# A change to a kernel

A Trainium2 kernel in Tile. Each change is traced through the code before it is run; then its result is given, and at the end why.

## The inputs

From the reference program:

~~~python
D_MODEL = 1024
BATCH = 1
SEQ = 1024
DEPTH = 1
DEC_BATCH = 8
DEC_SEQ = 1
PAST_LEN = 2048
PAGE_SIZE = 128
MIX_WIDTH = 2 * D_MODEL
SSD_WIDTH = MIX_WIDTH // 2
SSD_HEAD_DIM = 64
SSD_HEADS = SSD_WIDTH // SSD_HEAD_DIM
SSD_GROUPS = 4
SSD_HEADS_PER_GROUP = SSD_HEADS // SSD_GROUPS
SSD_STATE = 128
SSD_CHUNK = 128
CONV_W = 4
CONV_DIM = SSD_WIDTH + 2 * SSD_GROUPS * SSD_STATE
ATT_WIDTH = MIX_WIDTH // 4
ATT_HEAD_DIM = 64
ATT_HEADS = ATT_WIDTH // ATT_HEAD_DIM
DILATED_PAIRS = ((128, 1), (512, 4), (2048, 16))
MAX_WINDOW = 2048
ATT_BLOCK = 128
ROPE_THETA = 500000.0
ROPE_DIM = ATT_HEAD_DIM // 4
MEM_LEN = 256
CROSS_WIDTH = MIX_WIDTH // 4
CROSS_HEADS = 4
CROSS_HEAD_DIM = CROSS_WIDTH // CROSS_HEADS
NORM_EPS = 1e-6
N_IN = 2 * SSD_WIDTH + 2 * SSD_GROUPS * SSD_STATE + SSD_HEADS + 4 * ATT_WIDTH + 2 * CROSS_WIDTH
kernel_name = 'hymba_ssd_dilated_swa_memxattn_step'
F32 = jnp.float32
~~~

The reference program's inputs, by name, type and shape:

~~~text
x_prompt: float32 [1, 1024, 1024]
x_sample: float32 [8, 1, 1024]
mem_prompt: float32 [1, 256, 1024]
cache_win_k: float32 [1, 8, 2048, 8, 64]
cache_win_v: float32 [1, 8, 2048, 8, 64]
cache_mem_k: float32 [1, 8, 256, 4, 128]
cache_mem_v: float32 [1, 8, 256, 4, 128]
state_conv: float32 [1, 8, 3, 2048]
state_ssm: float32 [1, 8, 16, 64, 128]
pos_sample: int32 [8, 1]
ln_g: float32 [1, 1024]
w_in: float32 [1, 1024, 6160]
conv_w: float32 [1, 4, 2048]
conv_b: float32 [1, 2048]
dt_bias: float32 [1, 16]
a_log: float32 [1, 16]
d_skip: float32 [1, 16]
ssd_norm_g: float32 [1, 1024]
mem_norm_g: float32 [1, 1024]
w_mem_kv: float32 [1, 1024, 1024]
w_out: float32 [1, 2048, 1024]
final_norm_g: float32 [1024]
~~~

## The kernel

This version passes the check below. Parts that the changes do not touch are left out, as marked.

~~~python
import math
from collections import deque
from contextlib import ExitStack
import numpy as np
import concourse.bass as bass
import concourse.tile as tile
from concourse import mybir
from concourse._compat import with_exitstack
F32 = mybir.dt.float32
F32R = mybir.dt.float32r
I32 = mybir.dt.int32
AF = mybir.ActivationFunctionType
ALU = mybir.AluOpType
AX = mybir.AxisListType
PSUM = bass.MemoryType.PSUM
DRAM = bass.MemoryType.DRAM
P = 128
D = 1024
S = 1024
NB = 8
NT = S // P
KT = D // P
TOK = S + NB
CH = TOK // 3
EPS = 1e-6
BIG = 1.0e30
HUGE = 3.0e38
C_Z, C_X, C_B, C_C, C_DT = 0, 1024, 2048, 2560, 3072
C_Q, C_K, C_V, C_GA, C_QC, C_GC = 3088, 3600, 4112, 4624, 5136, 5648
@with_exitstack
def hybrid_step(ctx: ExitStack, tc: tile.TileContext, i, o):
    nc = tc.nc
    PE, ACT, DVE, POOL, SP = nc.tensor, nc.scalar, nc.vector, nc.gpsimd, nc.sync
    const = ctx.enter_context(tc.tile_pool(name="const", bufs=1))
    dram = ctx.enter_context(tc.tile_pool(name="dram", bufs=1, space=DRAM))
    phase = {}
    def psum_phase(name, **bufs):
        if phase:
            phase["guard"].__exit__(None, None, None)
        phase["guard"] = tc.tile_pool(name="psum" + name, bufs=1, space=PSUM, reuse_waits="tile")
        phase["pool"], phase["bufs"] = phase["guard"].__enter__(), bufs
    def bank(tag, name):
        return phase["pool"].tile([P, 512], F32, tag=tag, name=name, bufs=phase["bufs"][tag])
    psum_phase("A", acc=2, sc=2, tp=2, o=2)
    def load(name, shape, dt=F32, src=None, pool=const):
        t = pool.tile(shape, dt, tag=name, name=name)
        late(SP.dma_start(t, i[name] if src is None else src))
        return t
    hold = []
    def late(ins):
        if hold:
            after(hold[0], ins)
    def as32(ap):
        return ap.bitcast(F32)
    def split(h, l, src, hi=ACT, lo=POOL, mid=None):
        if hi is ACT:
            ACT.copy(h, src)
        else:
            hi.tensor_copy(h, src)
        lo.tensor_tensor(l, src, as32(h), op=ALU.subtract)
    ident = const.tile([P, P], F32, tag="ident", name="ident")
    identr = const.tile([P, P], F32R, tag="identr", name="identr")
    nhalf = const.tile([P, 1], F32, tag="nhalf", name="nhalf")
    POOL.memset(nhalf, -0.5)
    def rstd(out, ss, n, scale, eps):
        POOL.tensor_scalar(out, ss, scale, eps, op0=ALU.mult, op1=ALU.add)
        POOL.tensor_tensor(out, out, nhalf[:n], op=ALU.pow)
    guards = {}
    def open_pool(name, side="left"):
        guards[name] = tc.tile_pool(name=name, bufs=1, side=side, reuse_waits="tile")
        return guards[name].__enter__()
    def close_pool(*names):
        for name in names:
            guards.pop(name).__exit__(None, None, None)
# ... lines 75 to 77 left out
    def add(name, prepare, work, bar=False):
        fill.append([name, prepare, work, None, bar])
    def spend(ns):
        now[0] += ns
        for b in list(background):
            if now[0] >= b[0]:
                wait = next(b[1], None)
                if wait is None:
                    background.remove(b)
                else:
                    b[0] = now[0] + wait
    def ahead(most=2):
        for n, x in enumerate(list(fill)[:most]):
            if x[3] is None and not (n and fill[0][4] and fill[0][0] != "weights"):
                x[3] = (x[1](),)
    def step():
        while item or fill:
            if not item:
                ahead()
                x = fill.popleft()
                item.append((x[0], x[2](*x[3])))
            ns = next(item[0][1], None)
            if ns is not None:
                spend(ns)
                return ns
            finished.add(item.pop()[0])
        return 0
    def until(name):
        while name not in finished:
            if not step():
                assert name in finished, name
    def drain():
        while step():
            pass
    def drive(main, ratio):
        owed = 0.0
        for ns in main:
            owed += -ns if ns < 0 else ns * ratio
            if ns > 0:
                spend(ns)
            while owed > 0:
                ns = step()
                if not ns:
                    owed = 0.0
                owed -= ns
    def later(ns, work):
        background.append([now[0] + ns, work])
    def settle():
        while background:
            b = min(background)
            now[0] = max(now[0], b[0])
            spend(0)
    def product():
        return next(x for x in reversed(nc.cur_bb.bb.instructions) if x.engine == mybir.EngineType.PE)
    def after(product, ins):
        sync = mybir.DependencyInfo(mybir.DependencyClass.Sync, mybir.DependencyReason.DATA)
        tc.add_manual_dep(ins.ins, product.name, sync, reason="pace")
    small = ctx.enter_context(tc.tile_pool(name="small", bufs=1))
    sm_ = lambda shape, tag: small.tile(shape, F32, tag=tag, name=tag)
# ... lines 137 to 139 left out
    cat_d = dram.tile([2, NT, P, 8, P], F32, tag="cat_d", name="cat_d")
    z_d = dram.tile([8, P, S], F32, tag="z_d", name="z_d")
    w2_ = open_pool("w2", "right")
    hp_ = open_pool("hpool", "right")
    hTh = hp_.tile([P, KT, TOK], F32R, tag="hTh", name="hTh")
    hTl = hp_.tile([P, KT, TOK], F32R, tag="hTl", name="hTl")
# ... lines 146 to 149 left out
    def wpiece(name, src, n, start=None):
        if name in ("k3", "v2", "v3"):
            raw = xp_.tile([P, D], F32, tag="x", name="raw_" + name, bufs=2).rearrange("p (k n) -> p k n", k=2)
        elif name in ("q2", "q3"):
            raw = xp_.tile([P, 4, 512], F32, tag="mth" if name == "q2" else "mtl", name="raw_" + name)[:, :2]
        else:
            raw = wp_.tile([P, 2, 512], F32, tag="raw", name="raw_" + name, bufs=2)
# ... lines 157 to 160 left out
        h = wp_.tile([P, 2, 512], F32R, tag="wh", name="wh_" + name, bufs=5)
        l = wp_.tile([P, 2, 512], F32R, tag="wl", name="wl_" + name, bufs=5)
        split(h[:, :, :n], l[:, :, :n], raw[:, :, :n], lo=DVE)
        return h, l
    def wslot(name, cols, start=None, pieces=range(4)):
        out = []
        for j in pieces:
            off, src = 0, []
            for c0, n in cols:
                src.append((i["w_in"][256 * j:256 * j + 256, c0:c0 + n], off))
                off += n
            out.append(wpiece(f"{name}{j}", src, off, start))
        return out
    def tok_major(ps, slot, xh, xl, n=512, middle=None):
        for kt in range(KT):
            if kt == KT // 2 and middle:
                middle()
            wh, wl = (t[:, kt % 2, :n] for t in slot[kt // 2])
            PE.matmul(ps, lhsT=xh(kt), rhs=wh, start=(kt == 0), stop=False)
            PE.matmul(ps, lhsT=xh(kt), rhs=wl, start=False, stop=(kt == KT - 1 and not xl))
            if xl:
                PE.matmul(ps, lhsT=xl(kt), rhs=wh, start=False, stop=(kt == KT - 1))
            spend(640.0 if xl else 427.0)
    low = [DVE]
    def fslot(name, c0, n=P, w=None, start=None):
        raw = w2_.tile([P, KT, P], F32, tag="fraw", name="raw_" + name, bufs=2)[:, :, :n]
        load = SP.dma_start(raw, (i["w_in"] if w is None else w)[:, c0:c0 + n].rearrange("(k p) n -> p k n", p=P))
        if start:
            after(start, load)
        h = w2_.tile([P, KT, P], F32R, tag="fwh", name="wh_" + name, bufs=2)[:, :, :n]
        l = w2_.tile([P, KT, P], F32R, tag="fwl", name="wl_" + name, bufs=2)[:, :, :n]
        split(h, l, raw, lo=low[0])
        return h, l
    q_d = dram.tile([S, 512], F32, tag="q_d", name="q_d")
    def gain(name, pool):
        t = pool.tile([P, D], F32, tag="gain", name=name)
        SP.dma_start(t, i[name].unsqueeze(0).to_broadcast([P, D]))
        return t
    def norm_T(pool, name, src, n, g, dh, dl):
        x = pool.tile([P, D], F32, tag="x", name="x_" + name, bufs=2)[:n]
        SP.dma_start(x, src)
        sq = pool.tile([P, D], F32, tag="xsq", name="xsq_" + name)[:n]
        ss = pool.tile([P, 1], F32, tag="ss", name="ss_" + name, bufs=2)[:n]
        ACT.activation(sq, x, AF.Square, accum_out=ss)
        rs = pool.tile([P, 1], F32, tag="rs", name="rs_" + name, bufs=2)[:n]
# ... lines 206 to 216 left out
    def gain_of(name):
        def get():
            if name not in gains:
                gains[name] = gain(name, xp_)
            return gains[name]
        return get
    norms = {}
    def norm_start(T):
        if T in range(NT + 1):
            cs = slice(T * P, T * P + P) if T < NT else slice(S, TOK)
            src = i["x_prompt"][cs] if T < NT else i["x_sample"]
            high, low = (hTh[:, :, cs], hTl[:, :, cs]) if T < NT else (hTs[:, :, :NB], hTs[:, :, NB:])
            norms[T] = norm_T(xp_, f"{T}", src, cs.stop - cs.start, gain_of("ln_g"), high, low)
        elif T in ("m0", "m1"):
            ms = slice(int(T[1]) * P, int(T[1]) * P + P)
            norms[T] = norm_T(xp_, T, i["mem_prompt"][ms], P, gain_of("mem_norm_g"), mth[:, :, ms], mtl[:, :, ms])
        if T in norms:
            next(norms[T])
    def norm_end(T):
        for _ in norms.pop(T, ()):
            pass
    hTs = xc_.tile([P, KT, 2 * NB], F32R, tag="hTs", name="hTs")
# ... lines 239 to 246 left out
    def rope(out, x, n, c, s, eng):
        t = xp_.tile([P, 4, 8, 8], F32, tag="ropet", name="ropet")[:n]
        cb, sb = (v.unsqueeze(1).to_broadcast([n, 8, 8]) for v in (c, s))
        x1, x2 = x[:, :, 0:8], x[:, :, 8:16]
        eng.tensor_tensor(t[:, 0], x1, cb, op=ALU.mult)
        eng.tensor_tensor(t[:, 1], x2, sb, op=ALU.mult)
        eng.tensor_tensor(t[:, 2], x2, cb, op=ALU.mult)
        eng.tensor_tensor(t[:, 3], x1, sb, op=ALU.mult)
        eng.tensor_tensor(out[:, :, 0:8], t[:, 0], t[:, 1], op=ALU.subtract)
        eng.tensor_tensor(out[:, :, 8:16], t[:, 2], t[:, 3], op=ALU.add)
    def feature_tile(name, c0, done, m=P, lead=0):
        def work(wh, wl):
            for c in range(3):
                cs = slice(c * CH - (lead if c else 0), (c + 1) * CH)
                ps = bank("acc", f"{name}_{c}")[:m, :cs.stop - cs.start]
                for kt in range(KT):
                    PE.matmul(ps, lhsT=wh[:, kt], rhs=hTh[:, kt, cs], start=(kt == 0), stop=False)
                    PE.matmul(ps, lhsT=wl[:, kt], rhs=hTh[:, kt, cs], start=False, stop=False)
                    PE.matmul(ps, lhsT=wh[:, kt], rhs=hTl[:, kt, cs], start=False, stop=(kt == KT - 1))
                    if kt == KT - 1:
                        done(ps, c, cs)
                    yield 437.0
        add(name, lambda: fslot(name, c0, m), lambda slot: work(*slot))
    def gate(acc, key, kt, gs, name):
        def done(ps, c, cs):
            t = gp_.tile([P, CH], F32, tag="gt", name=f"gt_{name}{c}", bufs=2)
            g = gp_.tile([P, CH], F32, tag="gg", name=f"gg_{name}{c}", bufs=3)
# ... lines 274 to 284 left out
    def z_tile(f):
        zs_ = []
        def done(ps, c, cs):
            if c == 0:
                zs_.append(gp_.tile([P, S], F32, tag="z", name=f"z{f}"))
            z = zs_[0]
            t = gp_.tile([P, CH], F32, tag="gt", name=f"tz{f}{c}", bufs=2)
            ACT.activation(t, ps, AF.Tanh, scale=0.5)
            n = min(cs.stop, S) - cs.start
            DVE.scalar_tensor_tensor(z[:, cs.start:cs.start + n], t[:, :n], 1.0, ps[:, :n], op0=ALU.add, op1=ALU.mult)
            if n < CH:
                DVE.scalar_tensor_tensor(zs[:, f], t[:, n:], 1.0, ps[:, n:], op0=ALU.add, op1=ALU.mult)
                SP.dma_start(z_d[f], z)
        feature_tile(f"z{f}", C_Z + P * f, done)
    def sample_attention(b_, name, H, sets, q_rows, rows_k, rows_v, scale, new, out):
        hd, R = 512 // H, NB * H
        t_ = lambda shape, tag, bufs=1: b_.tile(shape, F32, tag=tag, name=tag + name, bufs=bufs)
        wide = lambda tag, bufs: b_.tile([P, 512], F32, tag=tag, name=tag + name, bufs=bufs)
# ... lines 303 to 313 left out
        W = sets * P + (NB if new else 0)
# ... lines 315 to 362 left out
        def load_v(n):
            if n < len(order):
                g, s_, c = order[n]
                tiles[n] = wide("kt", 5)
                SP.dma_start(tiles[n], rows_v(4 * g + c, s_))
# ... lines 368 to 397 left out
    CS = 128 ** -0.5
# ... lines 399 to 401 left out
    def sample_cross(b_):
        qc_d = dram.tile([NB, 512], F32, tag="qc_d", name="qc_d")
        tp = bank("tp", "qcT")
        for c in range(4):
            PE.transpose(tp[:NB, c * P:(c + 1) * P], qcs[:, c], ident)
        qcr = b_.tile([NB, 512], F32, tag="qcr", name="qcr")
        DVE.tensor_copy(qcr, tp[:NB])
        SP.dma_start(qc_d, qcr)
        mem = lambda a: lambda b, s_: a[b, s_ * P:(s_ + 1) * P]
        yield from sample_attention(b_, "m", 4, 2, qc_d, mem(ck), mem(cv), CS, None, oXs)
    def samples():
        yield from sample_attention(sa_, "w", 8, 3, qs_d, win(wk), win(wv), 0.125, (o["win_k_s"], o["win_v_s"], 3.0), oAs)
        while "qc3" not in finished:
            yield 1000.0
        yield from sample_cross(sa_)
    qs_d = dram.tile([NB, 512], F32, tag="qs_d", name="qs_d")
    mth = xp_.tile([P, KT, 256], F32R, tag="mth", name="mth")
    mtl = xp_.tile([P, KT, 256], F32R, tag="mtl", name="mtl")
    def join(out, ps, low):
        DVE.tensor_copy(out[:2 * NB], ps[:2 * NB])
        SP.dma_start(low, out[NB:2 * NB])
        DVE.tensor_tensor(out[:NB], out[:NB], low, op=ALU.add)
    def token_tile(name, T, out, row, middle=None):
# ... lines 425 to 427 left out
        t = xp_.tile([P, 512], F32, tag="qkv", name=f"{name}sb{T}", bufs=2)
# ... lines 429 to 431 left out
        else:
            tok_major(ps[:2 * NB], slot, lambda kt: hTs[:, kt], None)
            join(t, ps, xp_.tile([P, D], F32, tag="xsq", name=f"{name}low")[:NB, :512])
# ... lines 435 to 441 left out
    def memory_tile(f, slot):
        wh, wl = slot
        ps = bank("acc", f"mem{f}")[:, :256]
        for kt in range(KT):
            PE.matmul(ps, lhsT=wh[:, kt], rhs=mth[:, kt], start=(kt == 0), stop=False)
            PE.matmul(ps, lhsT=wl[:, kt], rhs=mth[:, kt], start=False, stop=False)
            PE.matmul(ps, lhsT=wh[:, kt], rhs=mtl[:, kt], start=False, stop=(kt == KT - 1))
        t = xp_.tile([P, 512], F32, tag="qkv", name=f"mkv{f}", bufs=2)[:, :256]
        DVE.tensor_copy(t, ps)
        SP.dma_start(o["mem_k" if f < 4 else "mem_v"][:, f % 4], t)
        spend(2600.0)
    def next_norm(T):
        def middle():
            norm_start(T + 2)
            norm_end(T + 1)
            if T + 1 == NT:
                for k, t in enumerate((hTh, hTl)):
                    POOL.tensor_copy(t[:, :, S:], hTs[:, :, k * NB:(k + 1) * NB])
        return middle
# ... lines 461 to 464 left out
    posf = xc_.tile([NB, 1], F32, tag="posf", name="posf")
    DVE.tensor_copy(posf, pos)
    ang = xc_.tile([NB, 8], F32, tag="ang", name="ang")
    DVE.tensor_scalar(ang, inv, posf, None, op0=ALU.mult)
    turn = xc_.tile([NB, 8], F32, tag="turn", name="turn")
    turni = xc_.tile([NB, 8], I32, tag="turni", name="turni")
# ... lines 471 to 473 left out
    red = xc_.tile([NB, 8], F32, tag="red", name="red")
# ... lines 475 to 479 left out
    for sign in (1.0, -1.0):
        over = xc_.tile([NB, 8], F32, tag=f"over{sign}", name="over")
# ... lines 482 to 484 left out
    sin_s = xc_.tile([NB, 8], F32, tag="sin_s", name="sin_s")
    cos_s = xc_.tile([NB, 8], F32, tag="cos_s", name="cos_s")
    halfpi = xc_.tile([NB, 1], F32, tag="halfpi", name="halfpi")
    POOL.memset(halfpi, math.pi / 2)
    ACT.activation(sin_s, red, AF.Sin)
    neg = xc_.tile([NB, 8], F32, tag="neg", name="neg")
# ... lines 491 to 501 left out
    selr = small.tile([P, 16], F32R, tag="selr", name="selr")
# ... lines 503 to 538 left out
    mkh = cp_.tile([P, 4, 256], F32R, tag="mkh", name="mkh")
    mkl = cp_.tile([P, 4, 256], F32R, tag="mkl", name="mkl")
    mvh = cp_.tile([P, 2, 4, P], F32R, tag="mvh", name="mvh")
    mvl = cp_.tile([P, 2, 4, P], F32R, tag="mvl", name="mvl")
    q_c, cacc = {}, {}
    def q_tile(c):
        def done(ps, n, cs):
            if n == 0:
                q_c[c] = [cp_.tile([P, S], F32R, tag=t, name=f"{t}{c}", bufs=3) for t in ("qch", "qcl")]
            qh, ql = q_c[c]
            e = min(cs.stop, S) - cs.start
            split(qh[:, cs.start:cs.start + e], ql[:, cs.start:cs.start + e], ps[:, :e], lo=DVE)
            if e < CH:
                DVE.tensor_copy(qcs[:, c], ps[:, e:])
        feature_tile(f"qc{c}", C_QC + P * c, done)
    def cross_attention():
        units = [(c, b, t) for c in range(4) for b in range(2) for t in range(2)]
        ps, pts, N = {}, {}, len(units)
        for n in range(N + 3):
            if n < N:
# ... lines 559 to 562 left out
                mx = cp_.tile([P, 3, 2], F32, tag="cmx", name=f"cmx{n}", bufs=4)
                p = ps[n] = cp_.tile([P, 2, 256], F32, tag="cp", name=f"cp{n}", bufs=3)
                for k in range(2):
                    T = 4 * b + 2 * t + k
# ... lines 567 to 578 left out
            if 2 <= n < N + 2:
# ... lines 580 to 584 left out
                pts[n - 2] = [cp_.tile([P, 2, 256], F32R, tag=x, name=f"{x}{n}", bufs=2) for x in ("cpth", "cptl")]
                split(*pts[n - 2], tp, lo=DVE)
                yield 436.0
            if n >= 3:
# ... lines 589 to 597 left out
                if t == 1:
                    if b == 0:
                        cacc[c] = ca_.tile([P, S], F32, tag="cacc", name=f"cacc{c}", bufs=4)
# ... lines 601 to 606 left out
    for f in range(8):
        t = cp_.tile([P, 256], F32, tag="mkr", name=f"mkr{f}", bufs=2)
# ... lines 609 to 634 left out
    selw, wts = ap_.tile([P, 8, P], F32R, tag="selw", name="selw"), ap_.tile([P, 3, P], F32R, tag="wts", name="wts")
    stage = ap_.tile([P, 8, P], F32, tag="att", name="selw_raw")
# ... lines 637 to 639 left out
    ml_d = dram.tile([4, 96, P], F32, tag="ml_d", name="ml_d")
    aacc = {}
    kl, halves = [], [slice(64 * h, 64 * h + 64) for h in range(2)]
    for h in range(2):
        kl.append(ap_.tile([P, S], F32R, tag=f"kl{h}", name=f"kl{h}"))
        POOL.memset(as32(kl[h][halves[1 - h]]), 0.0)
    raw_qk, qk = {}, {}
    def load_qk(hp, c):
        hs = slice(hp * P, (hp + 1) * P)
        raw_qk[hp, c] = [ap_.tile([P, 4, 2, 64], F32, tag=t, name=f"{t}_{hp}{c}", bufs=2) for t in ("qt", "kt")]
        for t, src in zip(raw_qk[hp, c], (q_d, o["win_k"])):
            SP.dma_start(t, src[512 * c:512 * c + 512, hs].rearrange("(c p) (h d) -> p c h d", p=P, h=2))
    def split_qk(hp, c):
        qt, kt = raw_qk.pop((hp, c))
        qs4 = ap_.tile([P, 4, 4, 64], F32R, tag="qs4", name=f"qs4_{hp}{c}")
        ks4 = ap_.tile([P, 4, 2, 2, 64], F32R, tag="ks4", name=f"ks4_{hp}{c}")
        kls = ap_.tile([P, 4, 2, 64], F32R, tag="kls", name=f"kls_{hp}{c}")
        ACT.copy(qs4[:, :, 0:4:3], qt)
        POOL.tensor_tensor(qs4[:, :, 1:3], qt, as32(qs4[:, :, 0:4:3]), op=ALU.subtract)
        ACT.copy(ks4.rearrange("p c h t d -> p (c h) t d"),
                 kt.rearrange("p c h d -> p (c h) d").unsqueeze(2).to_broadcast([P, 8, 2, 64]))
        POOL.tensor_tensor(kls, kt, as32(ks4[:, :, :, 0]), op=ALU.subtract)
        qk[hp, c] = qs4, ks4, kls
    def window_attention(hp):
        hs = slice(hp * P, (hp + 1) * P)
        big = lambda tag, dt=F32, bufs=1: ap_.tile([P, S], dt, tag=tag, name=f"{tag}_{hp}", bufs=bufs)
# ... lines 666 to 695 left out
        v1, v2, v3 = (ap_.tile([P, 8, P], F32, tag=f"v{n}", name=f"v{n}_{hp}") for n in range(3))
# ... lines 697 to 700 left out
        ml = ap_.tile([P, 2, 2, 3, 8], F32, tag="ml", name=f"ml_{hp}")
        acc = ap_.tile([P, 8, 3, P], F32, tag="acc", name=f"acc_{hp}")
# ... lines 703 to 715 left out
        def scores(n):
            nonlocal ob
            if n < N:
# ... lines 719 to 725 left out
                for h in range(2):
                    p = ps[n, h] = ap_.tile([P, 256], F32, tag="p", name=f"p_{hp}{n}{h}", bufs=7)
# ... lines 728 to 733 left out
        def transposed(n):
            nonlocal ob
            if 3 <= n < N + 3:
                k = len(units[n - 3][5])
                tp = bank("tp", f"pT_{hp}{n}").rearrange("p (h k) -> p h k", h=2)
                pt = pts[n - 3] = ap_.tile([P, 2, 256], F32, tag="pt", name=f"pt_{hp}{n}", bufs=3)
# ... lines 740 to 780 left out
    def merge(hp, ml, acc):
        tp = bank("tp", f"mlT_{hp}")
        PE.transpose(tp[:96, :P], ml.rearrange("p a h r u -> p (a h r u)"), ident)
        mlT = ap_.tile([96, P], F32, tag="mlT", name=f"mlT_{hp}", bufs=1)
        DVE.tensor_copy(mlT, tp[:96, :P])
        SP.dma_start(ml_d[hp], mlT)
        rb = ap_.tile([16, 2, 3, P], F32, tag="rb", name=f"rb_{hp}", bufs=1)
# ... lines 788 to 793 left out
        mm = ap_.tile([16, P], F32, tag="mm", name=f"mm_{hp}", bufs=1)
        wt = ap_.tile([16, 3, P], F32, tag="wt", name=f"wt_{hp}", bufs=1)
# ... lines 796 to 814 left out
        aacc[hp] = ap_.tile([P, S], F32, tag="att", name=f"att_{hp}")
# ... lines 816 to 827 left out
    def projections(names):
        for name in names.split():
            n = int(name[-1])
            if name[0] == "z":
                z_tile(n)
            else:
                feature_tile(name, C_GA + P * n, gate(aacc, f"att{n}", n, gsA[:, n], f"a{n}"))
# ... lines 835 to 852 left out
    one = lambda shape, tag, dt=F32: sc_.tile(shape, dt, tag=tag, name=tag)
    tmp = lambda shape, tag, dt=F32: dp_.tile(shape, dt, tag=tag, name=tag)
    dtT = zp_.tile([P, TOK], F32, tag="zt", name="dtT", bufs=3)[:32]
# ... lines 856 to 859 left out
    def dt_slot():
        raw = w2_.tile([P, KT, P], F32, tag="fraw", name="raw_dt", bufs=2)[:, :, :16]
        SP.dma_start(raw, i["w_in"][:, C_DT:C_DT + 16].rearrange("(k p) n -> p k n", p=P))
        w = w2_.tile([P, KT, P], F32R, tag="fwh", name="w_dt", bufs=2)[:, :, :32]
        split(w[:, :, :16], w[:, :, 16:], raw, lo=DVE)
        return w
    def dt_raw(w):
        for c in range(3):
            ps = bank("acc", f"dt_{c}")[:32, :CH]
            cs = slice(c * CH, (c + 1) * CH)
            for kt in range(KT):
                PE.matmul(ps, lhsT=w[:, kt], rhs=hTh[:, kt, cs], start=(kt == 0), stop=False)
                PE.matmul(ps, lhsT=w[:, kt], rhs=hTl[:, kt, cs], start=False, stop=(kt == KT - 1))
                yield 290.0
            ACT.copy(dtT[:, cs], ps)
        later(4000.0, dt_work())
# ... lines 876 to 923 left out
    ss_d = dram.tile([4, S], F32, tag="ss_d", name="ss_d")
    rs_d = dram.tile([4, S], F32, tag="rs_d", name="rs_d")
    def conv_tile(ft, pool, key):
        def silu(half):
            xc = xconv[key]
            t = cv_.tile([P, 512], F32, tag="tanh", name=f"th{ft}{half.start}")[:, :half.stop - half.start]
            ACT.activation(t, xc[:, half], AF.Tanh)
            DVE.scalar_tensor_tensor(xc[:, half], t, 1.0, xc[:, half], op0=ALU.add, op1=ALU.mult)
        def last():
            yield 2500.0
            silu(slice(2 * CH, S))
            ready.add(key)
        def done(ps, c, cs):
            if c == 0:
                xconv[key] = pool.tile([P, S], F32, tag=key[0], name=f"xc{ft}")
# ... lines 939 to 952 left out
        def place(ps, c, cs):
            if ft == 7 and c == 2:
                end.append(lambda: done(ps, c, cs))
            else:
                done(ps, c, cs)
            if ft == 7 and c == 0:
                early()
# ... lines 960 to 962 left out
    def conv_group(g):
        pool = (cvA_, cvB_)[g % 2]
        for key, ft in (("xB", 8 + g), ("x0", 2 * g), ("xC", 12 + g), ("x1", 2 * g + 1)):
            conv_tile(ft, pool, (key, g))
    def ssd_group(g):
# ... lines 968 to 970 left out
        for f in (2 * g, 2 * g + 1):
            zt[f] = zp_.tile([P, TOK], F32, tag="zt", name=f"zt{f}", bufs=3)[:, :S]
# ... lines 973 to 980 left out
        for k in range(13):
            ns = 0.0
            if k < 8:
# ... lines 984 to 988 left out
                xds[T] = sp_.tile([P, 4, 64], F32, tag="xdt", name=f"xdt{g}{T}", bufs=8)
                DVE.tensor_tensor(xds[T], x4, bc64(dt[:, T, hs]), op=ALU.mult)
                xes[T] = sp_.tile([P, 4, 64], F32, tag="xdd", name=f"xdd{g}{T}", bufs=3)
                DVE.tensor_tensor(xes[T], x4, bc64(dtd[:, T, hs]), op=ALU.mult)
                bts[T] = sp_.tile([P, P], F32, tag="bt", name=f"bt{g}{T}", bufs=3)
                DVE.tensor_copy(bts[T], tp[:, 256:384])
                ns += 327.0
            if k in (1, 5):
# ... lines 997 to 1001 left out
                cbms[b] = sp_.tile([P, 4, P], F32, tag="cbm", name=f"cbm{g}{b}", bufs=2)
                DVE.tensor_tensor(cbms[b], cbp.rearrange("p (t l) -> p t l", t=4), tri.unsqueeze(1).to_broadcast([P, 4, P]), op=ALU.mult)
                ns += 872.0
            if 2 <= k < 10:
                T = k - 2
                sn = bank("tp", f"sn{g}{T}")[:, :256]
                PE.matmul(sn, lhsT=bts.pop(T), rhs=xes.pop(T).rearrange("p h d -> p (h d)"), start=True, stop=True)
                new = sp_.tile([P, 4, 64], F32, tag="st", name=f"st{g}{T}", bufs=8)
# ... lines 1010 to 1012 left out
                else:
                    stc = sp_.tile([P, 4, 64], F32, tag="stc", name=f"stc{g}{T}")
# ... lines 1015 to 1018 left out
            if k >= 6 and k % 2 == 0:
# ... lines 1020 to 1024 left out
                for n in range(4):
                    T = 4 * b + n
# ... lines 1027 to 1031 left out
                yt = sp_.tile([P, 512], F32, tag="yt", name=f"yt{g}{u}")
# ... lines 1033 to 1037 left out
            if 2 <= k < 10:
# ... lines 1039 to 1042 left out
                m = ms[u] = sp_.tile([P, 4, P], F32, tag="m", name=f"m{g}{u}", bufs=4)
                for T in range(4):
                    ACT.activation(m[:, T], ab[:, cols(T)], AF.Relu, scale=-1.0, bias=acs[:, 4 * b + T, 4 * g + h:4 * g + h + 1])
                cx = cxs[u] = sp_.tile([P, 512], F32, tag="cx", name=f"cx{g}{u}", bufs=4)
# ... lines 1047 to 1054 left out
        so = sp_.tile([P, 256], F32, tag="so", name=f"so{g}", bufs=1)
# ... lines 1056 to 1058 left out
    def group_norm(g, zt):
        sr = zp_.tile([P, 256], F32, tag="sr", name=f"sr{g}", bufs=1)
        for b in range(2):
            sqs = [zp_.tile([P, 512], F32, tag="sq", name=f"sq{g}{b}{f}", bufs=2) for f in range(2)]
# ... lines 1063 to 1073 left out
        rs = zp_.tile([P, 8], F32, tag="rs", name=f"rs{g}", bufs=1)
# ... lines 1075 to 1080 left out
        for b in range(2):
            half = slice(512 * b, 512 * b + 512)
            rb = zp_.tile([P, 512], F32, tag="rsb", name=f"rsb{g}{b}", bufs=1)
# ... lines 1084 to 1097 left out
    raws, cts = {}, {}
    def out_raw(stage, half, q):
        r0 = 1024 * (1 - stage) + 256 * q
        name = f"oraw{stage}{half}{q}"
        if stage and (half or q > 1):
            raw = b_.tile([P, D], F32, tag="oraw", name=name, bufs=3)
        elif (stage, half, q) == (0, 0, 2):
            raw = w2_.tile([P, KT, P], F32, tag="fraw", name=name, bufs=2).rearrange("p k n -> p (k n)")
        else:
            raw = cv_.tile([P, D], F32, tag="oraw", name=name, bufs=2)
        raw = raw.rearrange("p (k n) -> p k n", k=2)
        SP.dma_start(raw, i["w_out"][r0:r0 + 256, 512 * half:512 * half + 512].rearrange("(k p) n -> p k n", p=P))
        return raw
    def out_piece(stage, half, q):
        name = f"{stage}{half}{q}"
        if (stage, half, q) in raws:
            raw = raws.pop((stage, half, q))
        else:
            raw = out_raw(stage, half, q)
        wh = out["ow"].tile([P, 2, 512], F32R, tag="owh", name="owh" + name, bufs=8)
        wl = out["ow"].tile([P, 2, 512], F32R, tag="owl", name="owl" + name, bufs=8)
        split(wh, wl, raw, lo=DVE)
        pieces[half, q] = wh, wl
    def x_raw(stage, T):
        ct = w2_.tile([P, 8, P], F32, tag="fraw", name=f"oct{stage}{T}", bufs=2)
        SP.dma_start(ct, cat_d[stage, T])
        return ct
    def x_split(stage, T, ct):
        xh, xl = (w2_.tile([P, 8, P], F32R, tag=t, name=f"o{t}{stage}{T}", bufs=2) for t in ("fwh", "fwl"))
        split(xh, xl, ct, lo=DVE)
        return xh, xl
    def early():
        ct = x_raw(0, 0)
        for q in range(3):
            raws[0, 0, q] = out_raw(0, 0, q)
        cts[0] = x_split(0, 0, ct)
    def out_chunk(stage, *Ts, fin=None):
        rows = lambda T: P if T < NT else NB
        def prepare():
            x = []
            for T in Ts:
                n = rows(T)
                if T == NT:
                    both = out["ow"].tile([P, 8, 2 * NB], F32R, tag="oxs", name=f"oxs{stage}")
                    xh, xl = both[:, :, :NB], both[:, :, NB:]
                    split(xh, xl, catSs if stage else catAXs, lo=DVE)
                elif T in cts:
                    xh, xl = cts.pop(T)
                else:
                    xh, xl = x_split(stage, T, x_raw(stage, T))
                xt = None
                if stage == 1:
                    xt = fin.tile([P, D], F32, tag="ox", name=f"ox{T}", bufs=2)[:n]
                    SP.dma_start(xt, i["x_prompt"][T * P:T * P + P] if T < NT else i["x_sample"])
                    POOL.tensor_tensor(yo[T][:n], yo[T][:n], xt, op=ALU.add)
                x.append((xh, xl, xt) if T < NT else (both, None, xt))
            return x
        def norm(T, sq):
            n, y = rows(T), yo[T][:rows(T)]
            if T == NT:
                sq = fin.tile([P, D], F32, tag="ox", name="olow", bufs=2)[:n]
                SP.dma_start(sq, yo[T][NB:2 * NB])
                DVE.tensor_tensor(y, y, sq, op=ALU.add)
            ss = fin.tile([P, 2], F32, tag="oss", name=f"oss{T}", bufs=2)[:n]
            for half in range(2):
                hs = slice(512 * half, 512 * half + 512)
                ACT.activation(sq[:, hs], y[:, hs], AF.Square, accum_out=ss[:, half:half + 1])
            POOL.tensor_tensor(ss[:, 0:1], ss[:, 0:1], ss[:, 1:2], op=ALU.add)
            rstd(ss[:, 0:1], ss[:, 0:1], n, 1.0 / D, EPS)
            dst = o["y"][T * P:T * P + n] if T < NT else o["y_s"]
            for cs in (slice(0, 512), slice(512, D)) if T == NT - 1 else (slice(0, D),):
                DVE.scalar_tensor_tensor(y[:, cs], y[:, cs], ss[:, 0:1], fg[:n, cs], op0=ALU.mult, op1=ALU.mult)
                SP.dma_start(dst[:, cs], y[:, cs])
        def work(xs):
            for half in range(2):
                ps = [bank("acc" if T < NT else "sc", f"op{stage}{T}{half}")[:rows(T) if T < NT else 2 * NB] for T in Ts]
                steps = [(kt, n) for kt in range(8) for n in range(len(Ts))]
                steps.sort(key=lambda x: -x[1] if half and Ts[0] else x[1])
                for at, (kt, n) in enumerate(steps):
                    T = Ts[n]
                    if half and at == 8:
                        ahead(1 + (T == NT))
                    wh, wl = (t[:, kt % 2] for t in pieces[half, kt // 2])
                    xh, xl, _ = xs[n]
                    parts = [(xh, wh), (xh, wl)] if T == NT else [(xh, wh), (xh, wl), (xl, wh)] if stage or Ts[0] else [(xh, wh), (xl, wh), (xh, wl)]
                    for j, (x, w) in enumerate(parts):
                        PE.matmul(ps[n], lhsT=x[:, kt], rhs=w, start=(kt == 0 and j == 0), stop=(kt == 7 and j == len(parts) - 1))
                    if kt == 7:
                        m = rows(T) if T < NT else 2 * NB
                        v = yo[T][:m, 512 * half:512 * half + 512]
                        if stage == 0:
                            ACT.copy(v, ps[n])
                        else:
                            DVE.tensor_tensor(v, v, ps[n], op=ALU.add)
                            if half:
                                norm(T, xs[n][2])
                    yield 640.0 if T < NT else 427.0
        add(f"out{stage}{Ts[-1]}", prepare, work, len(Ts) > 1)
    out = {}
    def open_out(_):
        close_pool("hpool")
        out["ow"] = open_pool("ow", "right")
        yo.extend(cvA_.tile([P, D], F32, tag=t, name=f"yo{T}") for T, t in enumerate(("xB", "x0", "xC", "x1")))
        out_chunk(0, 0, 1)
        for T in range(2, N1):
            out_chunk(0, T)
        out_piece(0, 0, 0)
        out_piece(0, 0, 1)
        end.pop()()
        out_piece(0, 0, 2)
        out_piece(0, 0, 3)
        ahead()
        for q in range(4):
            out_piece(0, 1, q)
        cvp = sc_.tile([P, 16, 3], F32, tag="cvp", name="cvp")
        POOL.tensor_copy(cvp, tails[:, :, :3])
        SP.dma_start(o["conv"], cvp)
        for _ in range(8):
            yield 500.0
    for g in range(3):
        conv_group(g + 1)
        if g == 2:
            add("open", lambda: None, open_out, True)
        until(f"conv{9 + g}")
        drive(ssd_group(g), (2.0, 2.0, 2.9)[g])
    xs_d = dram.tile([NB, 1024], F32, tag="xs_d", name="xs_d")
    bc_d = dram.tile([2, NB, 512], F32, tag="bc_d", name="bc_d")
    dt_d = dram.tile([NB, 16], F32, tag="dt_d", name="dt_d")
    def sample_conv():
        all_ = zp_.tile([P, TOK], F32, tag="zt", name="sconv", bufs=3)
        cut = lambda n, k: all_[:, n:n + 16 * NB * k]
        sv, new = (cut(n, 3).rearrange("p (f b k) -> p f b k", f=16, k=3) for n in (0, 384))
        u, t = (cut(n, 1).rearrange("p (f b) -> p f b", f=16) for n in (768, 896))
        SP.dma_start(dt_d, dts)
        SP.dma_start(sv, i["state_conv"])
        POOL.tensor_copy(new[:, :, :, 0:2], sv[:, :, :, 1:3])
        POOL.tensor_copy(new[:, :, :, 2], xsr)
        SP.dma_start(o["conv_s"], new)
        bc = lambda ap: ap.to_broadcast([P, 16, NB])
        DVE.tensor_tensor(u, xsr, bc(cw[:, :, 3:4]), op=ALU.mult)
        DVE.tensor_tensor(u, u, bc(cb.unsqueeze(2)), op=ALU.add)
        for k in range(3):
            DVE.tensor_tensor(t, sv[:, :, :, k], bc(cw[:, :, k:k + 1]), op=ALU.mult)
            DVE.tensor_tensor(u, u, t, op=ALU.add)
        ACT.activation(t, u, AF.Tanh)
        DVE.scalar_tensor_tensor(u, t, 1.0, u, op0=ALU.add, op1=ALU.mult)
        yield 38000.0
        for q in range(4):
            tp = bank("tp", f"xs{q}")
            for k in range(4):
                PE.transpose(tp[:NB, k * P:(k + 1) * P], u[:, 4 * q + k], ident)
            row = cv_.tile([P, 512], F32, tag="tanh", name=f"xrow{q}")[:NB]
            DVE.tensor_copy(row, tp[:NB])
            SP.dma_start(xs_d[:, 512 * q:512 * q + 512] if q < 2 else bc_d[q - 2], row)
            yield 1500.0
        finished.add("sample_conv")
    until("open")
    later(12000.0, sample_conv())
    drive(ssd_group(3), 1.5)
    close_pool("spool", "convB", "scpool")
    def sample_ssm(b_):
        t_ = lambda shape, tag, bufs=1: b_.tile(shape, F32, tag=tag, name=tag, bufs=bufs)
        x, dtc, na, dk = t_([P, 64], "sx"), t_([P, 1], "sdt"), t_([P, 1], "sna"), t_([P, 1], "sdk")
        bt, ct = t_([P, P], "sB"), t_([P, P], "sC")
        while "sample_conv" not in finished:
            yield 500.0
        SP.dma_start(x, xs_d.rearrange("b (h p) -> (b h) p", p=64))
        for t, src in ((bt, bc_d[0]), (ct, bc_d[1])):
            SP.dma_start(t, src.rearrange("b (g n) -> (b g) n", g=4).unsqueeze(1).to_broadcast([32, 4, P]))
        SP.dma_start(dtc, dt_d.rearrange("b (h o) -> (b h) o", o=1))
        SP.dma_start(na, i["a_log"].rearrange("(h o) -> h o", o=1).unsqueeze(0).to_broadcast([NB, 16, 1]))
        SP.dma_start(dk, i["d_skip"].rearrange("(h o) -> h o", o=1).unsqueeze(0).to_broadcast([NB, 16, 1]))
        ACT.activation(na, na, AF.Exp)
        DVE.tensor_tensor(na, na, dtc, op=ALU.mult)
        ACT.activation(na, na, AF.Exp, scale=-1.0)
        y_d = dram.tile([NB, 1024], F32, tag="y_d", name="y_d")
        xd, ys = t_([P, 64], "sxd"), t_([P, 64], "sys")
        DVE.tensor_scalar(xd, x, dtc, None, op0=ALU.mult)
        n8 = 8
        wide, hw, nq = [P, n8, P], {}, 64 // n8
        for k in range(nq + 2):
            while k == 4 and "out11" not in finished:
                yield 500.0
            if k < nq:
                hw[k] = h, w = t_(wide, "sh", 2), t_(wide, "sw", 2)
                r = slice(n8 * k, n8 * k + n8)
                after(product(), SP.dma_start(h, i["state_ssm"][:, r]))
                POOL.tensor_tensor(w, xd[:, r].unsqueeze(2).to_broadcast(wide), bt.unsqueeze(1).to_broadcast(wide), op=ALU.mult)
            if 1 <= k <= nq:
                h, w = hw[k - 1]
                DVE.scalar_tensor_tensor(h, h, na, w, op0=ALU.mult, op1=ALU.add)
                SP.dma_start(o["ssm_s"][:, n8 * (k - 1):n8 * k], h)
                POOL.tensor_tensor(w, h, ct.unsqueeze(1).to_broadcast(wide), op=ALU.mult)
            if k >= 2:
                DVE.tensor_reduce(ys[:, n8 * (k - 2):n8 * (k - 1)], hw.pop(k - 2)[1], axis=AX.X, op=ALU.add)
            yield 5000.0 if k > 3 else 2500.0
        DVE.scalar_tensor_tensor(ys, x, dk, ys, op0=ALU.mult, op1=ALU.add)
        SP.dma_start(y_d.rearrange("b (h p) -> (b h) p", p=64), ys)
        yr = t_([NB, 1024], "yr")
        SP.dma_start(yr, y_d)
        yield 3000.0
        tp = bank("tp", "ysT")
        for k in range(8):
            PE.transpose(tp[:, NB * k:NB * k + NB], yr[:, k * P:(k + 1) * P], ident[:NB, :NB])
        yz, sq = t_([P, 8, NB], "yz"), t_([P, 8, NB], "ysq")
        DVE.tensor_tensor(yz, tp[:, :64].rearrange("p (f b) -> p f b", b=NB), zs, op=ALU.mult)
        DVE.tensor_tensor(sq, yz, yz, op=ALU.mult)
        yield 2000.0
        ps = bank("tp", "yss")
        PE.matmul(ps[:, :64], lhsT=ones, rhs=sq.rearrange("p f b -> p (f b)"), start=True, stop=True)
        rs, ss = t_([P, 4, NB], "yrs"), t_([P, 8, NB], "yss")
        DVE.tensor_copy(ss, ps[:, :64].rearrange("p (f b) -> p f b", b=NB))
        ssv = ss.rearrange("p (g f) b -> p g f b", f=2)
        DVE.tensor_tensor(rs, ssv[:, :, 0], ssv[:, :, 1], op=ALU.add)
        POOL.tensor_scalar(rs, rs, 1.0 / 256, 4 * EPS, op0=ALU.mult, op1=ALU.add)
        POOL.tensor_tensor(rs, rs, nhalf.unsqueeze(2).to_broadcast([P, 4, NB]), op=ALU.pow)
        yzv = yz.rearrange("p (g f) b -> p g f b", f=2)
        DVE.tensor_tensor(yzv, yzv, rs.unsqueeze(2).to_broadcast([P, 4, 2, NB]), op=ALU.mult)
        DVE.tensor_tensor(catSs, yz, ng.unsqueeze(2).to_broadcast([P, 8, NB]), op=ALU.mult)
    op2 = open_pool("op2")
    fg = gain("final_norm_g", op2)
    yo += [op2.tile([P, D], F32, tag=f"yo{T}", name=f"yo{T}") for T in range(N1, NT + 1)]
    b_ = open_pool("bpool")
    for q in range(4):
        raws[1, 0, q] = out_raw(1, 0, q)
    raws[1, 1, 0] = out_raw(1, 1, 0)
    later(0, sample_ssm(b_))
    for Ts in ((4,), (5,), (6,), (NT, 7)):
        out_chunk(0, *Ts)
    def next_weights(_):
        for half in range(2):
            for q in range(4):
                out_piece(1, half, q)
        yield from ()
    add("weights", lambda: None, next_weights, True)
    for Ts in ((0, 1), (2,), (3,), (4,), (5,), (6,), (NT,), (7,)):
        out_chunk(1, *Ts, fin=op2)
    until("out16")
    settle()
    drain()
    close_pool("bpool", "op2", "conv", "convA", "zpool", "ow", "w2")
    phase["guard"].__exit__(None, None, None)
IN_SHAPES = ["x_prompt", "x_sample", "mem_prompt", "cache_win_k", "cache_win_v", "cache_mem_k", "cache_mem_v",
             "state_conv", "state_ssm", "pos_sample", "ln_g", "w_in", "conv_w", "conv_b", "dt_bias", "a_log",
             "d_skip", "ssd_norm_g", "mem_norm_g", "w_mem_kv", "w_out", "final_norm_g"]
OUTS = {
    "y": (S, D), "y_s": (NB, D), "win_k": (S, 512), "win_v": (S, 512), "mem_k": (P, 4, 256), "mem_v": (P, 4, 256),
    "conv": (P, 16, 3), "ssm": (1024, 128), "win_k_s": (NB, 512), "win_v_s": (NB, 512),
    "conv_s": (P, 16, NB, 3), "ssm_s": (P, 64, 128),
}
def feature_tiles(a):
    a = a.reshape(a.shape[:-1] + (a.shape[-1] // P, P))
    return np.ascontiguousarray(np.moveaxis(a, (-1, -2), (0, 1)))
def arrays_in(inp):
    a = {n: np.asarray(inp[n]) for n in IN_SHAPES}
    out = {
        "x_prompt": a["x_prompt"][0], "x_sample": a["x_sample"][:, 0], "mem_prompt": a["mem_prompt"][0],
        "cache_win_k": a["cache_win_k"].reshape(NB, 2048, 512), "cache_win_v": a["cache_win_v"].reshape(NB, 2048, 512),
        "cache_mem_k": a["cache_mem_k"].reshape(NB, 256, 512), "cache_mem_v": a["cache_mem_v"].reshape(NB, 256, 512),
        "state_conv": feature_tiles(a["state_conv"][0]), "state_ssm": a["state_ssm"].reshape(P, 64, 128),
        "pos_sample": a["pos_sample"], "ln_g": a["ln_g"][0], "w_in": a["w_in"][0],
        "conv_w": feature_tiles(a["conv_w"][0]), "conv_b": feature_tiles(a["conv_b"][0]),
        "dt_bias": a["dt_bias"][0], "a_log": a["a_log"][0], "d_skip": a["d_skip"][0],
        "ssd_norm_g": feature_tiles(a["ssd_norm_g"][0]), "mem_norm_g": a["mem_norm_g"][0],
        "w_mem_kv": a["w_mem_kv"][0], "w_out": a["w_out"][0], "final_norm_g": a["final_norm_g"],
    }
    out["dt_bias_p"], out["a_log_p"] = (np.tile(a[n][0], (P, 1)) for n in ("dt_bias", "a_log"))
    out["d_skip_p"] = np.repeat(a["d_skip"][0].reshape(8, 2).T, 64, axis=0)
    inv = (500000.0 ** (-np.arange(8) / 8.0)).astype(np.float32)
    ang = (np.arange(S, dtype=np.float32)[:, None] * inv).astype(np.float64)
    lay = lambda t: np.ascontiguousarray(t.astype(np.float32).reshape(NT, P, 8).transpose(1, 0, 2))
    out["cos"], out["sin"], out["inv"] = lay(np.cos(ang)), lay(np.sin(ang)), inv
    out["ident"] = np.eye(P, dtype=np.float32)
    off = np.arange(P)[:, None] + P - np.arange(256)[None]
    out["mask1"] = np.where((off >= 0) & (off <= P), 0.0, -BIG).astype(np.float32)
    row = np.arange(P)[:, None, None]
    to = np.arange(8)[None, :, None] + 8 * (np.arange(P)[None, None] // 64)
    out["selw"] = 0.5 * ((row == to) | (row == to + 32)).astype(np.float32)
    off = np.arange(P)[:, None] - np.arange(P)[None]
    out["mask3"] = np.where((off >= 0) & (off % 2 == 0), 0.0, -BIG).astype(np.float32)
    row = np.arange(P) % 32
    for H in (8, 4):
        out[f"hmask{H}"] = (row[:, None] == np.arange(512)[None] // (512 // H)).astype(np.float32)
    out["selb"] = (np.arange(P)[:, None] // 32 == np.arange(4)[None]).astype(np.float32)
    out["eyen"] = np.where(np.eye(NB) > 0, 0.0, -BIG).astype(np.float32)
    out["tri"] = np.triu(np.ones((P, P), np.float32))
    out["sel"] = np.concatenate([np.eye(16), np.eye(16), np.zeros((96, 16))]).astype(np.float32)
    return {n: np.ascontiguousarray(v) for n, v in out.items()}
def kernel(**inputs):
    import concourse.bacc as bacc
    from concourse.bass_utils import run_bass_kernel_spmd
    nc = bacc.Bacc("TRN2", target_bir_lowering=False, num_devices=1)
    arrays = arrays_in(inputs)
    i = {n: nc.dram_tensor(n, a.shape, mybir.dt.from_np(a.dtype), kind="ExternalInput").ap() for n, a in arrays.items()}
    o = {n: nc.dram_tensor("o_" + n, s, F32, kind="ExternalOutput").ap() for n, s in OUTS.items()}
    with tile.TileContext(nc, schedule_with_timeline_sim=True) as tc:
        hybrid_step(tc, i, o)
    r = run_bass_kernel_spmd(nc, [arrays], core_ids=[0]).results[0]
    r = {n: np.asarray(r["o_" + n]) for n in OUTS}
    conv = r["conv"].transpose(2, 1, 0).reshape(1, 1, 3, 2048)
    conv_s = r["conv_s"].transpose(2, 3, 1, 0).reshape(1, NB, 3, 2048)
    mem = lambda a: np.ascontiguousarray(a.transpose(2, 1, 0)).reshape(1, 1, 256, 4, 128)
    return (
        r["y"].reshape(1, S, D), r["y_s"].reshape(NB, 1, D),
        r["win_k"].reshape(1, 1, S, 8, 64), r["win_v"].reshape(1, 1, S, 8, 64),
        mem(r["mem_k"]), mem(r["mem_v"]),
        np.ascontiguousarray(conv), r["ssm"].reshape(1, 1, 16, 64, 128),
        r["win_k_s"].reshape(1, NB, 1, 8, 64), r["win_v_s"].reshape(1, NB, 1, 8, 64),
        np.ascontiguousarray(conv_s), r["ssm_s"].reshape(1, NB, 16, 64, 128),
    )
~~~

## The check

Each version is built for the chip and then run in the instruction-level simulator with its race detector on. The run must end, and the outputs must be finite and agree with the reference within bounds. A version can fail by a data race, a semaphore race, a deadlock, NaN or inf, wrong values, a read of memory that it has not written, or a refusal by the build. The simulator fills memory that was never written with NaN and refuses most reads of bytes that still belong to an earlier tile. Tile gives a tile its slot at its first write; tiles of one tag take their slots in the order in which the code first writes them, while other ready work may be reordered; a deadlock over slots is found when the kernel is built.

## Change 1, to the kernel above

~~~diff
--- before.py
+++ after.py
@@ -1295,7 +1295,7 @@
         SP.dma_start(y_d.rearrange("b (h p) -> (b h) p", p=64), ys)
         yr = t_([NB, 1024], "yr")
         SP.dma_start(yr, y_d)
-        yield 3000.0
+        yield 10000.0
         tp = bank("tp", "ysT")
         for k in range(8):
             PE.transpose(tp[:, NB * k:NB * k + NB], yr[:, k * P:(k + 1) * P], ident[:NB, :NB])
~~~

### Trace

1. The single hunk changes `yield 3000.0` to `yield 10000.0` in `sample_ssm`, between `SP.dma_start(yr, y_d)` and `tp = bank("tp", "ysT")`. It adds no operand, tile, tag, bank or semaphore. It moves the place in emission order of everything after it: the `ysT` and `yss` tiles in PSUM tag `tp`, then `yz`, `ysq`, `yrs`, `yss` and `catSs`.

2. What does the number do? `later(0, sample_ssm(b_))` puts the generator in `background`. `spend` does `now[0] += ns` and resumes it only `if now[0] >= b[0]`, then sets `b[0] = now[0] + wait`. The number is therefore no delay on the chip; it decides which Python call emits first. Dependencies follow the traced order, so a reader traced before its writer does not wait for that writer.

3. Who reads what the tail writes? The tail's last line is `DVE.tensor_tensor(catSs, yz, ng..., op=ALU.mult)`. The reader is in `out_chunk.prepare`: `split(xh, xl, catSs if stage else catAXs, lo=DVE)` for `T == NT`, stage 1. That chunk is named `out18`, since NT = 8. Question: is its `prepare` called after the tail?

4. When is `out18` prepared? Stage 1 is queued as (0,1), (2), (3), (4), (5), (6), (NT), (7). In `step`, a new item begins with `ahead()`, whose `most=2` prepares `fill[0]` and `fill[1]`. When `out16` is about to start, `fill` is [out16, out18, out17]. `out16` has `bar` False, from `len(Ts) > 1`, so the test `not (n and fill[0][4] ...)` lets `out18` be prepared too. `until("out16")` returns, and `settle()` comes, later than this point. So the deadline is the end of `out15`, not the end of `out16`. The call in `work`, `ahead(1 + (T == NT))`, needs `at == 8`; a single chunk has `at` 0 to 7 and never reaches it.

5. How much clock lies between `out11` and that deadline? Each single chunk has 2 halves of 8 steps at `yield 640.0`, which is 10240. `out12`, `out13`, `out14` and `out15` give 4 x 10240 = 40960. `finished.add` for `out11` happens in the step that starts `out12`, so call that clock 0. `out18` is prepared at clock 40960, after the last spend of `out15`.

6. When can the tail run? The loop holds at `while k == 4 and "out11" not in finished: yield 500.0`, so k = 4 is emitted no earlier than the first spend in `out12`, clock 640. With `nq = 8` the loop runs k = 0..9; k = 4..9 each give `yield 5000.0`. Clock advances by 640, so 5000 becomes 8 x 640 = 5120, and six of them take 30720. The `ys`, `y_d` and `yr` lines are then emitted at 31360 at the earliest.

7. The old value: 3000 rounds to 3200, so the transposes come at 34560. Then `yield 2000.0` rounds to 2560, giving `catSs` at 37120. A late release from the 500 poll adds about 640, still below 40960. The passing order has the writer first.

8. The new value: 10000 rounds to 10240. The transposes come at 41600 and `catSs` at 44160. Both are past 40960. Even with no rounding, 30000 + 10000 + 2000 = 42000 exceeds 40960. A later start of k = 4 only worsens it, so the unseen yields of `ssd_group` and the state of `sample_conv` cannot rescue it.

9. Could another write fill `catSs` first? The only printed write is the tail's last line. The allocation is not among the printed lines, and no other fill of it is seen. `ACT.copy(h, src)` in `split` is thus traced with no earlier writer of `catSs`; the tail's write, emitted during `out16`, comes after that read and cannot feed it.

10. Remaining places: `tp` has rotating bufs and both tail tiles are written and read within the generator, so a later point is only another turn. `bpool` stays open until after `settle()` and `drain()`, so `yr` and the tail's tiles still have their space. The round trip `ys` to `y_d` to `yr` keeps its traced order. These close.

11. Weighing: one fault, the same on every schedule because it lies in emission order. The stage 1 sample chunk copies `catSs` before anything has written it. The first symptom is a read of unwritten memory; NaN in `y_s` would only follow from it. Forecast: the version fails on that read.

Verdict before the run: it reads memory that it has not written, or goes out of bounds (chance of passing: 3 in 100).

### Result

The version read memory that it had not written, or went out of bounds.

~~~text
RuntimeError: Attempt to read data for sbuf tensor catSs_76 (id: 13) accessed memory that's uninitialized
~~~

## Trying a fix

Steps 4 to 8 found this fault: `catSs_76`, uninitialized, is the tile that stage 1's `prepare` reads at clock 40960, while `yield 10000.0` puts its writer at 44160. Queueing `(NT,)` behind `(7,)` moves that read to 51200 and leaves the longer wait in force.

~~~diff
--- before.py
+++ after.py
@@ -1331,5 +1331,5 @@
         yield from ()
     add("weights", lambda: None, next_weights, True)
-    for Ts in ((0, 1), (2,), (3,), (4,), (5,), (6,), (NT,), (7,)):
+    for Ts in ((0, 1), (2,), (3,), (4,), (5,), (6,), (7,), (NT,)):
         out_chunk(1, *Ts, fin=op2)
     until("out16")
~~~

The passing version wrote `catSs` before 40960, and the wait adds 7040, so the write comes before 48000 and the read at 51200 follows it. Tag `ox` now takes `ox6`, `ox7`, `ox8`, `olow` in two slots, each freed by earlier work. `x_split` for tile 7 moves to 40960, well behind tile 4 of the same `cat_d` half. A schedule surprise over slots remains a small risk. Chance of passing: 90 in 100.

The patched version passed the check.

The run confirms that with `(NT,)` queued last the sample chunk finds `catSs` written, and that the new slot order builds; the patched version was not run on a chip. It cures the order and keeps `yield 10000.0`. It gives up the chunk's place before `(7,)`, and the order still rests on counted yields; a wait by name in `prepare` would not. That tile 7's `cat_d` data is ready by 40960 rested on left-out lines.

## Why change 1 failed

The deciding rule, an order of emission, comes from the code: a read waits only for writes traced before it, and a background yield moves the place of later writes in that order. Before the change the shorter pause put the writer at 37120, ahead of the look-ahead. A chip would be harmed too (not run): the emitted read has no earlier write to wait for, so `y_s` would be computed from leftover bytes.

The trace in hindsight. Steps 4 to 8 decided it, and their counts hold on recount, apart from one remark in step 7.

Step 7 is false in "A late release from the 500 poll adds about 640": these spends are 640 each, above 500, so the poll resumes at every spend and adds 0.

Step 9 rested partly on the lines left out, where another fill of `catSs` could have stood; the message settles that none preceded the read. The pass of the patched version fits the count: `out16` adds 16 x 640 = 10240, so the sample chunk is prepared at 51200, behind the write at 44160.

To carry over. When a yield in a background generator is lengthened, add its rounded yields up to the write that a reader outside the generator needs and compare them with the clock at which the look-ahead emits the reader, not the clock at which the reader's own work begins.
